# A change to a kernel

A Trainium2 kernel in raw Bass. Each change is traced through the code before it is run; then its result is given, and at the end why.

## The inputs

From the reference program:

~~~python
D_MODEL = 1024
BATCH = 1
SEQ = 256
DEPTH = 2
POOL_WINDOWS = (2, 4, 8, 16)
POOL_GROUP = 128
POOL_WIDTH = POOL_GROUP * len(POOL_WINDOWS)
ATTN_HEADS = 8
HEAD_DIM = 64
ATTN_WIDTH = ATTN_HEADS * HEAD_DIM
MOBA_BLOCK = 256
MOBA_TOPK = 3
Q_CHUNK = 64
RNN_BLOCKS = 10
RNN_BLOCK = 128
RNN_WIDTH = RNN_BLOCKS * RNN_BLOCK
RNN_CONV = 4
RG_C = 8.0
D_FF = 2816
FFN_CONV = 3
EPS = 1e-6
NEG_INF = -1e30
N_EVEN = (DEPTH + 1) // 2
N_ODD = DEPTH // 2
N_MIXERS = 2
N_SSD_LAYERS = (DEPTH + N_MIXERS - 1) // N_MIXERS
N_MLA_LAYERS = DEPTH // N_MIXERS
N_SUBLAYERS = 3
FFN_RES_WEIGHT = 0.5
NORM_EPS = 1e-6
SSD_EXPAND = 2
D_INNER = SSD_EXPAND * D_MODEL
SSD_HEAD_DIM = 64
SSD_HEADS = D_INNER // SSD_HEAD_DIM
SSD_GROUPS = 8
SSD_HEADS_PER_GROUP = SSD_HEADS // SSD_GROUPS
SSD_STATE = 128
SSD_CONV = 5
SSD_CHUNK = 128
SSD_CONV_CH = D_INNER + 2 * SSD_GROUPS * SSD_STATE
SSD_IN = D_INNER + SSD_CONV_CH + 2 * SSD_HEADS
SSD_NORM_GROUP = D_INNER // SSD_GROUPS
MLA_HEADS = 16
def setup_inputs(seed=0):
    out = dict(first_inputs(seed))
    for name, value in second_inputs(seed + 1).items():
        if name != "x":
            out[name + "_2"] = value
    return out
def setup_inputs(seed=0):
    import zlib
    import numpy as np
    out = dict(_drawn_inputs(seed))
    spreads = {}
    factors = {'pa_q_gain': 4.872,
     'pa_k_gain': 5.288,
     'rg_conv_b': 2.82,
     'rg_b_a': 8.0,
     'rg_b_x': 8.0,
     'ffn_conv_b': 4.939,
     'ssd_conv_b_2': 7.462,
     'ssd_d_2': 8.0,
     'ssd_norm_g_2': 3.054,
     'mla_q_norm_g_2': 8.0,
     'mla_kv_norm_g_2': 7.453,
     'mla_q_head_g_2': 8.0,
     'mla_k_head_g_2': 8.0}
    for name, (base, spread) in spreads.items():
        noise = np.random.default_rng([zlib.crc32(name.encode()), seed]).standard_normal(out[name].shape)
        drawn = base * np.exp(spread * noise) if base else spread * noise
        out[name] = jnp.asarray(drawn.astype(out[name].dtype))
    for name, factor in factors.items():
        out[name] = (out[name] * factor).astype(out[name].dtype)
    return out
~~~

## The kernel

This version passes the check below. Parts that the changes do not touch are left out, as marked.

~~~python
from contextlib import ExitStack
import numpy as np
import concourse.bass as bass
from concourse import mybir
F32 = mybir.dt.float32
F32R = mybir.dt.float32r
I32 = mybir.dt.int32
BF16 = mybir.dt.bfloat16
ALU = mybir.AluOpType
ACT = mybir.ActivationFunctionType
AX = mybir.AxisListType
P = 128
T = 256
D = 1024
KD = D // P
FF = 2816
KF = FF // P
# ... lines 18 to 23 left out
SSD_H, SSD_G = 32, 8
# ... lines 25 to 33 left out
STAGES = [("pa_in", 8), ("pa_out", 4), ("f0_up", 22), ("f0_down", 11),
# ... lines 35 to 39 left out
N0, _n = {}, 0
for _name, _s in STAGES:
    N0[_name] = _n
    _n += _s
NSLABS = _n
SLABS = dict(STAGES)
# ... lines 46 to 52 left out
RESID, SUMS, HID, _h = {}, {}, {}, 0
# ... lines 54 to 102 left out
MODS_PER = {"f0_down": 2, "f1_down": 2, "g00_up": 2, "g00_down": 2, "ssd_out": 2, "g01_up": 2, "g01_down": 2,
# ... lines 104 to 108 left out
        last = [first + s + 2 for s in range(3 if name == "ssd_out" else 0, slabs - 3)] if name.endswith(("down", "out")) else \
# ... lines 110 to 118 left out
SPLITS, HALVED = [], []
# ... lines 120 to 134 left out
    def link(self, ins):
        self.wait(self.put(ins))
# ... lines 137 to 143 left out
def build(nc, x, slabs, par, con, tab, small, cvec, pos, wmod, out):
    with ExitStack() as ctx:
# ... lines 146 to 149 left out
        def over(name, shape, dt, at):
            return nc.alloc_sbuf_tensor_at(name, shape, dt, offset=at)
# ... lines 152 to 157 left out
        hh_at = (nc.sbuf_base + 31) // 32 * 32
        hl_at = hh_at + KF * T * 4
        HHL = sb("HHL", [P, 2, KF, T], F32R)
        HH, HL = HHL[:, 0], HHL[:, 1]
        A1 = sb("A1", [P, 16, T])
        a2_at = (nc.sbuf_base + 31) // 32 * 32
        A2 = sb("A2", [P, 16, T])
        S = sb("S", [P, 4096])
# ... lines 166 to 171 left out
        MG = sb("MG", [P, 2 * 24])
# ... lines 173 to 175 left out
        tiny = sb("tiny", [P, 256])
# ... lines 177 to 185 left out
        XG = over("XG", [P, KD, T], F32, hl_at)
        XGS = over("XGS", [P, KD, T + 2], F32, hl_at)
        TAIL = 12 * T * 4
        GG = over("GG", [P, RNN, T], F32, hh_at + TAIL)
        IX = over("IX", [P, RNN, T], F32, hl_at + TAIL)
# ... lines 191 to 202 stand in the diff
        VT1 = A1[:, 10:14, :].rearrange("p (k a) t -> p k (a t)", k=2)
        VT2 = A2[:, 0:8, :].rearrange("p (k a) t -> p k (a t)", k=2)
        KR = A2[:, 9, :]
        LHL = HHL[:, :, 16:21, :]
        LH, LL = HH[:, 16:21, :], HL[:, 16:21, :]
        KPART, KVAR = A2[:, 10, :], A2[:, 11, :]
        KSPLIT = over("KSPLIT", [P, T], F32R, a2_at + 12 * T * 4)
        QSUM = A1[:, 6, :]
        PAD = 16
        UP = over("UP", [P, 3, 4, PAD + T], F32, hh_at)
        QKF = A1[:, 14, :]
# ... lines 214 to 216 left out
        bank = [psum[:, b, :] for b in range(8)]
# ... lines 218 to 237 left out
        def col(name, k=0, i=None, step=0):
            if name == "nmix0":
                return CN[:, CON["first_gain"] + k:CON["first_gain"] + k + 1]
            at = COL[name] + k
            return PAR[:, at:at + 1] if i is None else PAR[:, bass.ds(i * step + at, 1)]
# ... lines 243 to 246 left out
        ident, ones = con_mat("ident"), con_mat("ones")
        def head_window(i):
            at = CON["head_rows"] + 2 - 2 * (i // 4)
            return CN[:, at:at + 32]
# ... lines 251 to 258 stand in the diff
        def _(sp):
            front = CON["pair64"]
            sp.dma_start(CN[:, 0:front], con[:, 0:front]).then_inc(q["ident_loaded"], 16)
# ... lines 262 to 269 left out
            def load(k, n):
                if n - RAW in FIRST:
                    sp.wait_ge(q["slab_used"], n - RAW + 1)
                else:
                    sp.wait_ge(q["lo_ready"], 2 * (SPLITS[n - RAW] + 1))
# ... lines 275 to 294 left out
        def _(pe):
            mm = nc.tensor.matmul
            norms = [0]
            def three(dst, n, j, xh, xl, start):
                k = SPLITS[n] % SPLIT
                wh, wl = hi[:, k, j * P:(j + 1) * P], lo[:, k, j * P:(j + 1) * P]
                mm(dst, wh, xh, start=start, stop=False, skip_group_check=True)
                mm(dst, wh, xl, start=False, stop=False, skip_group_check=True)
                return mm(dst, wl, xh, start=False, stop=False, skip_group_check=True)
            def up_slab(stage, s, i=None):
# ... lines 305 to 309 left out
                for m in range(2):
                    pe.wait_ge(q["lo_ready"], plus(2 * SPLITS[n] + m + 1, i, 8))
# ... lines 312 to 314 left out
                last.then_inc(q["slab_used"], 1)
# ... lines 316 to 320 left out
            def ssd_slab(s, between=lambda: None):
                n = N0["ssd_in"] + s
                if s >= 4:
                    pe.wait_ge(*ssd_count(s - 4))
                for m in range(1 if SSD_KINDS[s] == "D" else 2):
                    if m:
                        between()
                    pe.wait_ge(q["lo_ready"], 2 * SPLITS[n] + (2 if SSD_KINDS[s] == "D" else m + 1))
                    for kt in range(KD):
                        last = three(bank[n % 4][:, m * T:(m + 1) * T], n, m * KD + kt,
                                     XH[:, kt, :], XL[:, kt, :], start=(m == 0 and kt == 0))
                last.then_inc(q["slab_used"], 1)
            def raw_slab(stage, dst, wide=T, bank_of_sums=3):
# ... lines 334 to 352 left out
                def spread():
                    pe.wait_ge(q["diag_ready"], k + 1)
                    mm(bank[4][:, 0:T], ones, R[:, 0:T], start=True, stop=True).then_inc(q["spread_ready"], 1)
# ... lines 356 to 408 left out
            def gated_slab(stage, s, i=None):
# ... lines 410 to 413 left out
                for m in range(2):
                    pe.wait_ge(q["lo_ready"], plus(2 * SPLITS[n] + m + 1, i, 8))
                    for kt in range(KD):
                        last = wide(n, s, m, kt, kt == 0)
                last.then_inc(q["slab_used"], 1)
# ... lines 419 to 424 left out
            def ffn_down(stage, up, freed_by):
                n, last_slab = N0[stage], SLABS[stage] - 1
                pe.wait_ge(q["h_ready"], HID[stage] + 1)
                pe.wait_ge(q["lo_ready"], 2 * SPLITS[n] + 2)
# ... lines 429 to 432 left out
                last.then_inc(q["slab_used"], 1)
                with pe.Fori(0, 2) as i:
                    for s in range(1, 5):
                        n = N0[stage] + s
                        pe.wait_ge(q["h_ready"], plus(HID[stage] + s + 1, i, 4))
                        for kk in range(2):
                            pe.wait_ge(q["lo_ready"], plus(2 * SPLITS[n] + kk + 1, i, 8))
# ... lines 440 to 442 left out
                        last.then_inc(q["slab_used"], 1)
                assert last_slab == 10
                for s in (9, 10):
                    n = N0[stage] + s
                    pe.wait_ge(q["h_ready"], HID[stage] + s + 1)
                    pe.wait_ge(q["lo_ready"], 2 * SPLITS[n] + 2)
# ... lines 449 to 459 left out
                    last.then_inc(q["slab_used"], 1)
# ... lines 461 to 477 left out
            def up_stage(stage, preps, bank_of_sums=3):
# ... lines 479 to 484 left out
                loops = SLABS[stage] // 4 - 1
# ... lines 486 to 490 left out
            def down_slab(stage, s, i=None):
                n = N0[stage] + s
                pe.wait_ge(q["h_ready"], plus(HID[stage] + s + 1, i, 4))
                for kk in range(2):
                    pe.wait_ge(q["lo_ready"], plus(2 * SPLITS[n] + kk + 1, i, 8))
                    for m in range(KD):
                        if i is None:
                            xh, xl = HH[:, 2 * s + kk, :], HL[:, 2 * s + kk, :]
                        else:
                            xh = HH[:, bass.ds(i * 8 + 2 * s + kk, 1), :].rearrange("p a t -> p (a t)")
                            xl = HL[:, bass.ds(i * 8 + 2 * s + kk, 1), :].rearrange("p a t -> p (a t)")
# ... lines 502 to 510 stand in the diff
                if loops:
# ... lines 512 to 518 stand in the diff
                s = SLABS[stage] - 1
                n = N0[stage] + s
                pe.wait_ge(q["h_ready"], HID[stage] + s + 1)
                pe.wait_ge(q["lo_ready"], 2 * SPLITS[n] + 2)
                for m in range(KD):
                    for kk in range(2):
                        last = three(bank[4 + m // 2][:, m % 2 * T:(m % 2 + 1) * T], n, kk * KD + m,
                                     HH[:, 2 * s + kk, :], HL[:, 2 * s + kk, :], start=False)
                    if m % 2 and m < KD - 1:
                        last.then_inc(q["pair_summed"], 1)
                last.then_inc(q["slab_used"], 1)
# ... lines 530 to 649 left out
            for n in (6, 7):
# ... lines 651 to 674 left out
                last.then_inc(q["slab_used"], 1)
# ... lines 676 to 693 left out
            for s in range(1, RNN):
# ... lines 695 to 702 left out
                else:
                    for m in range(2):
                        pe.wait_ge(q["lo_ready"], 2 * SPLITS[n] + m + 1)
# ... lines 706 to 708 left out
                    last.then_inc(q["slab_used"], 1)
# ... lines 710 to 731 left out
            def expo(h):
                if h >= 2:
                    pe.wait_ge(q["decay_made"], h - 1)
                b = 4 + 2 * (h % 2)
                for d in range(2):
                    sel = selr[:, 32 * d + h:32 * d + h + 1].to_broadcast([P, P])
                    mm(bank[b + d][:, 0:3 * P], sel, acr[:, :], start=True, stop=False, skip_group_check=True)
                    both = bank[b + d].rearrange("p (a t) -> p a t", a=4)[:, d:3:2 - d, :]
                    mask = maskr[:, d * P:(d + 1) * P].rearrange("p (a t) -> p a t", a=1).to_broadcast([P, 2, P])
                    mm(both, identr[:, :], mask, start=False, stop=False,
                       skip_group_check=True).then_inc(q["expo_ready"], 1)
            def cb(g):
                if g >= 2:
                    pe.wait_ge(q["mt_ready"], 4 * (g - 1))
# ... lines 746 to 752 left out
            for s in range(2, 25):
                if s == 3:
                    pe.wait_ge(q["raw_kept"], 5)
                if s == 24:
                    pe.wait_ge(q["cols_ready"], 1)
                    expo(0)
                    expo(1)
# ... lines 760 to 766 stand in the diff
                    r = 2 * (11, 12, 14, 15).index(s)
                    turn_x(r)
                    turn_x(r + 1)
                if s == 21:
                    turn_exponents()
            def group_sums(g):
                pe.wait_ge(q["ysq_folded"], g + 1)
                to = group_bank(g)
                for j in range(2):
                    at = g % 2 * 512 + j * P
                    last = mm(to[:, j:j + 1], S[:, at:at + P], ones[:, 0:1],
                              start=(j == 0), stop=(j == 1), skip_group_check=True)
                last.then_inc(q["ysum_ready"], 1)
# ... lines 780 to 794 stand in the diff
                        last = mm(bank[2 + pair % 2][row:row + 64, 0:T], XST[:, pair, j, row:row + 64],
                                  MT[2 * pair % 4 + row // 64][:, j * T:(j + 1) * T], start=(j == 0), stop=(j == 1),
                                  skip_group_check=True)
                last.then_inc(q["y_ready"], 1)
            for pair in range(16):
                if 0 < pair < 15:
                    expo(2 * pair + 2)
                if pair == 0:
# ... lines 803 to 829 stand in the diff
            paced_up(N0["mla_in"] + 1, 10)
            pe.wait_ge(q["row_kept"], norms[0])
            up_slab("mla_in", 2)
            def latent_sums():
                pe.wait_ge(q["lat_kept"], 3)
                pe.wait_ge(q["x_ready"], 82)
                for c, tiles in ((0, (0, 1, 2)), (2, (3, 4))):
                    for j in range(2):
                        for k in tiles:
                            mm(bank[1][:, c + j:c + j + 1], S[:, (k + 4) * T + j * P:(k + 4) * T + (j + 1) * P],
                               ones[:, 0:1], start=(c == 0 and j == 0 and k == 0), stop=False,
# ... lines 841 to 871 left out
            for s in range(4):
# ... lines 873 to 882 left out
                for m in range(4):
                    if m % 2 == 0:
                        pe.wait_ge(q["lo_ready"], 2 * SPLITS[n] + m // 2 + 1)
# ... lines 886 to 890 left out
                last.then_inc(q["slab_used"], 1)
# ... lines 892 to 899 left out
            for m in range(8):
                if m % 4 == 0:
                    pe.wait_ge(q["lo_ready"], 2 * SPLITS[n] + m // 4 + 1)
# ... lines 903 to 908 left out
                if m % 2:
                    last.then_inc(q["mk_made"] if m < 7 else q["slab_used"], 1)
# ... lines 911 to 1006 left out
            out_tiles(1, 1, *range(KD)).then_inc(q["slab_used"], 1)
# ... lines 1008 to 1012 left out
        def _(act):
            f = nc.scalar.activation
            def split_hi(n, i=None, ahead=False):
# ... lines 1016 to 1031 left out
            def down_stage(stage, between={}):
                loops = SLABS[stage] // 4 if SLABS[stage] > 8 and not between else 0
                if loops:
                    with act.Fori(0, loops) as i:
                        for s in range(4):
                            split_hi(N0[stage] + s + 2, i)
                for s in range(4 * loops, SLABS[stage] - 1):
                    split_hi(N0[stage] + s + 2)
                    if s in between:
                        between[s]()
            norms = [0]
            def norm(stage, gain=None, layer=0, shift=None, bank_of_sums=3, then=None):
# ... lines 1044 to 1052 left out
                def scaled(kt):
                    if shift is None:
                        f(XG[:, kt, :], X[:, kt, :], ACT.Copy, scale=col(gain, kt)).then_inc(q["xg_ready"], 1)
                    else:
                        f(XGS[:, kt, 0:T], X[:, kt, :], ACT.Copy,
                          scale=MG[:, at // 3 + kt:at // 3 + kt + 1]).then_inc(q["xg_ready"], 1)
# ... lines 1059 to 1112 left out
            def conv_ffn(stage, layer):
                def pair(p, i=None):
                    b = p % 2
                    for side in range(2):
# ... lines 1117 to 1126 left out
                        for m in range(2):
                            k = 2 * p + m + 22 * side
                            last = f(S[:, b * 1024 + side * 512 + m * T:b * 1024 + side * 512 + (m + 1) * T],
                                     source[:, m * T:(m + 1) * T], ACT.Identity,
                                     scale=col(f"fconv{layer}", 88 + k, i, 4),
# ... lines 1132 to 1180 left out
            def attention(done, heads, scale, scores, first, also, begun=None, first_keys=T, values=None, last=None):
                depth = 3 if begun is None else 5
                def exps(h):
                    act.wait_ge(q["shift_ready"], done + h + 1)
                    if h >= 4:
                        act.wait_ge(q["turn_ready"], done + h - 3)
                    t = h % 4 * 8
                    for j in range(2):
                        at, seen = h % 4 * 512 + j * T, T if j else first_keys
                        last = f(S[:, at:at + seen], scores(h, j)[:, 0:seen], ACT.Exp, scale=scale(h, j),
                                 bias=tiny[:, t + 2 + j:t + 3 + j], accum_out=tiny[:, t + 4 + j:t + 5 + j])
                    last.then_inc(q["exp_ready"], 1)
# ... lines 1193 to 1220 left out
            for s in range(8):
# ... lines 1222 to 1230 left out
                if s < 4:
                    f(S[:, s * 512:(s + 1) * 512], b[:, :], ACT.Square).then_inc(q["qk_kept"], 1)
                    f(A1[:, 2 * s:2 * s + 2, :], b[:, :].rearrange("p (a t) -> p a t", a=2), ACT.Copy,
                      scale=col("q_gain" if s < 2 else "k_gain")).then_inc(evacuated[s % 2], 1)
# ... lines 1235 to 1252 left out
            def pool_tiles(h):
                if h == 6:
                    act.wait_ge(q["pool_mixed"], 1)
                    for g in range(4):
                        f(XH[:, g, :], bank[6 + g // 2][:, g % 2 * T:(g % 2 + 1) * T], ACT.Copy,
                          scale=col("pool_scale", g)).then_inc(q["cat_hi"], 1)
# ... lines 1259 to 1290 left out
            for s in range(RNN):
# ... lines 1292 to 1296 left out
                if s:
                    act.wait_ge(q["slab_used"], n + 1)
# ... lines 1299 to 1301 left out
                if s < 5:
                    for m in range(2):
                        t = 2 * s + m
                        last = f(S[:, t * T:(t + 1) * T], source[:, m * T:(m + 1) * T], ACT.Identity,
                                 scale=col("rconv", 30 + t), bias=col("rconvb", t))
                    last.then_inc(q["lin_ready"], 1)
                elif s == 5:
                    f(GG[:, 0:2, :], bank[n % 4].rearrange("p (a t) -> p a t", a=2),
                      ACT.Copy).then_inc(q["rg_evacuated"], 1)
# ... lines 1311 to 1328 left out
            def high(u):
                act.wait_ge(q["rg_state"], u + 1)
                f(HH[:, 2 * u:2 * u + 2, :], GG[:, 2 * u:2 * u + 2, :], ACT.Copy).then_inc(q["rg_high"], 1)
# ... lines 1332 to 1337 left out
            act.wait_ge(q["slab_used"], N0["rg_in"] + 10)
# ... lines 1339 to 1355 left out
            def ssd_silu(c):
                act.wait_ge(q["conv_kept"], c + 1)
                at = 2 * (SSD_TILES[c] % 8)
                dst = (A2 if SSD_TILES[c] < 8 else XS)[:, at:at + 2, :]
                f(dst, S[:, c % 2 * 512:(c % 2 + 1) * 512].rearrange("p (a t) -> p a t", a=2),
                  ACT.Silu).then_inc(q["silu_ready"], 1)
            def keep_turned(r):
                act.wait_ge(q["xs_turn"], r + 1)
                f(XST[:, r // 2 * 4:r // 2 * 4 + 4, r % 2, :], bank[4 + r % 4].rearrange("p (a t) -> p a t", a=4),
                  ACT.Copy).then_inc(q["xs_turned"], 1)
            def exps(h):
# ... lines 1367 to 1373 stand in the diff
                f(E[:, 4, :], bank[b + 1][:, T:T + P], ACT.Exp, bias=cols[:, 0, 32 + h:33 + h])
                f(E[:, 2:6:3, :], bank[b + 1][:, 0:T].rearrange("p (a t) -> p a t", a=2), ACT.Exp,
                  bias=cols[:, 1, 32 + h:33 + h]).then_inc(q["decay_made"], 1)
            for s in range(25):
                n = N0["ssd_in"] + s
                if s < 23 and s != 9:
                    split_hi(n + 3 if 1 <= s <= 8 else n + 2)
                if s == 24:
                    act.wait_ge(q["cols_ready"], 1)
# ... lines 1383 to 1388 stand in the diff
                    shifts_kept(1)
                    split_hi(n + 3)
# ... lines 1391 to 1403 left out
                elif s == 24:
                    f(LAST_TANH, b[:, :], ACT.Tanh, scale=0.5)
                    f(A1[:, 14:16, :], b.rearrange("p (a t) -> p a t", a=2), ACT.Copy,
                      scale=0.5).then_inc(q["gate_kept"], 1)
# ... lines 1408 to 1414 left out
                if s == 17:
# ... lines 1416 to 1418 left out
                    f(S[0:64, 2304:2560], S[0:64, 2304:2560], ACT.Exp, scale=-1.0).then_inc(q["dt_z"], 1)
# ... lines 1420 to 1429 left out
                    ssd_silu(15)
            def group_squares(g):
# ... lines 1432 to 1459 stand in the diff
            down_stage("g01_down")
            act.wait_ge(q["mod_ready"], 4)
            norm("g10_up", None, 1, 0, then=ACT.Silu)
            gated_ffn("g10_up")
            down_stage("g10_down")
            act.wait_ge(q["mod_ready"], 5)
            norm("mla_in", None, 1, 24)
            for s in range(3):
# ... lines 1468 to 1470 left out
                act.wait_ge(q["slab_used"], n + 1)
# ... lines 1472 to 1477 left out
                for t in (2 * s, 2 * s + 1):
                    if t < 5:
                        f(LH[:, t, :], b[:, t % 2 * T:(t % 2 + 1) * T], ACT.Copy,
                          scale=col("mqn", t) if t < 3 else col("mkn", t - 3))
# ... lines 1482 to 1489 left out
            def rope_rows(odd):
# ... lines 1491 to 1493 left out
                f(KH[rows, odd:MLA_H:2, :],
                  KR[rows, :].rearrange("p (a t) -> p a t", a=1).to_broadcast([64, MLA_H // 2, T]),
                  ACT.Copy).then_inc(q["rope_laid"], 1)
            for u in range(8):
# ... lines 1498 to 1501 left out
                else:
                    act.wait_ge(q["slab_used"], n + 1)
# ... lines 1504 to 1511 left out
            def copy_keys(u):
                src = bank[(6, 0, 1, 2)[u]].rearrange("p (a t) -> p a t", a=2)
                for odd in range(2):
                    rows = slice(64 * odd, 64 * odd + 64)
                    last = f(KH[rows, 4 * u + odd:4 * u + odd + 3:2, :], src[rows], ACT.Copy,
                             scale=col("mk_nope")[rows])
                last.then_inc(q["mk_copied"], 1)
            for u in range(4):
                if u < 3:
                    act.wait_ge(q["mk_made"], u + 1)
                else:
                    act.wait_ge(q["slab_used"], N0["mla_ukv"] + 1)
# ... lines 1524 to 1533 left out
            for r in range(4):
                if r < 3:
                    act.wait_ge(q["mv_made"], r + 1)
                else:
                    act.wait_ge(q["slab_used"], N0["mla_ukv"] + 2)
                f(VT2[:, r % 2, r // 2 * 512:(r // 2 + 1) * 512], bank[3 + r][:, :], ACT.Copy,
                  scale=tiny[:, 122 + r % 2:123 + r % 2]).then_inc(q["mv_kept"], 1)
# ... lines 1541 to 1553 left out
        def _(dve):
            v = nc.vector
            step = Steps(dve, q["vec_steps"])
            stt = v.scalar_tensor_tensor
            def two(ap, a=2):
                return ap.rearrange("p (a t) -> p a t", a=a)
# ... lines 1560 to 1563 left out
            def split_lo(n, i=None, halves=(0, 1), ahead=False):
                if n in FIRST:
                    n += 1
                if n >= NSLABS or n - 2 in FIRST and not ahead:
                    return
                k = SPLITS[n]
                for h in halves:
                    dve.wait_ge(q["hi_ready"], plus(2 * k + h + 1, i, 8))
                    at = slice(h * HALF, (h + 1) * HALF)
                    v.tensor_tensor(lo[:, k % SPLIT, at], raw[:, n % RAW, at],
                                    hi[:, k % SPLIT, at].bitcast(F32), ALU.subtract).then_inc(q["lo_ready"], 1)
# ... lines 1575 to 1578 left out
            def down_stage(stage, between={}, mods=0):
                loops = SLABS[stage] // 4 if SLABS[stage] > 8 and not between and not mods else 0
                if loops:
                    with dve.Fori(0, loops) as i:
                        for s in range(4):
                            split_lo(N0[stage] + s + 2, i)
                for s in range(4 * loops, SLABS[stage] - 2):
                    split_lo(N0[stage] + s + 2)
                    if s in between:
                        between[s]()
                    if s < SLABS[stage] - 3:
                        modulation(mods)
            def fold_squares(k, tiles):
                for m in tiles:
                    if m < 6:
                        dve.wait_ge(q["squares_ready"], 8 * k + m + 2)
                        step.link(v.tensor_tensor(S[:, 0:2 * T], S[:, 0:2 * T], S[:, m * T:(m + 2) * T], ALU.add))
                        continue
                    step.link(v.tensor_tensor(S[:, 0:T], S[:, 0:T], S[:, T:2 * T], ALU.add))
                    for t in (6, 7):
                        dve.wait_ge(q["squares_ready"], 8 * k + t + 1)
                        last = v.tensor_tensor(S[:, 0:T], S[:, 0:T], S[:, t * T:(t + 1) * T], ALU.add)
                        if t == 6:
                            step.link(last)
                    last.then_inc(q["squares_folded"], 1)
# ... lines 1604 to 1691 left out
            def modulation(count):
                for n in range(units[0], min(units[0] + count, MODS)):
                    w = modw[:, n % MODW, :]
                    dve.wait_ge(mod_loaded[n % MODW], 16 * (n // MODW + 1))
                    if n == 0:
                        dve.wait_ge(q["cond_ready"], 1)
                    v.tensor_tensor_reduce(out=w, in0=w, in1=cond[:, :], scale=1.0, scalar=0.0, op0=ALU.mult,
                                           op1=ALU.add, accum_out=MOD[:, n:n + 1]).then_inc(q["mod_used"], 1)
                    if n % 24 == 23:
                        modulation_ready(n // 24)
                units[0] = min(units[0] + count, MODS)
# ... lines 1703 to 1716 left out
                v.tensor_tensor(hl, two(buf), hh.bitcast(F32), ALU.subtract).then_inc(q["h_ready"], 1)
# ... lines 1718 to 2067 left out
                    dve.wait_ge(q["col_turn"], 1)
                    v.tensor_copy(cols[:, 0:2, :],
                                  bank[4][:, 0:128].rearrange("p (a t) -> p a t", a=2)).then_inc(q["cols_ready"], 1)
# ... lines 2071 to 2094 stand in the diff
                dve.wait_ge(q["yh_ready"], g + 1)
# ... lines 2096 to 2161 stand in the diff
            down_stage("g01_down", mods=MODS_PER["g01_down"])
            residual("g01_down", 16)
            norm("g10_up", 24, 72)
            gated_ffn("g10_up", mods=MODS_PER["g10_up"])
            down_stage("g10_down", mods=MODS_PER["g10_down"])
            residual("g10_down", 24)
            norm("mla_in", 32, 96)
            for s in range(3):
# ... lines 2170 to 2178 left out
                for t in (2 * s, 2 * s + 1):
# ... lines 2180 to 2186 left out
                    else:
                        v.tensor_tensor(A1[:, 5, :], src, CS[:, :], ALU.mult).then_inc(q["pe_scaled"], 1)
# ... lines 2189 to 2265 left out
        def _(pool):
# ... lines 2267 to 2272 left out
            pool.dma_start(A2[:, 0:12, :].rearrange("p a t -> p (a t)"), small).then_inc(q["late_loaded"], 16)
            pool.dma_start(A2[:, 12:16, :].rearrange("p a t -> p (a t)"), tab[:, 0:4 * T]).then_inc(q["late_loaded"], 16)
# ... lines 2275 to 2293 left out
            def group_factors(k, columns, to):
                pool.wait_ge(q["ysum_kept"], k)
                step.link(g.tensor_scalar(columns, columns, 1.0 / 256, EPS, ALU.mult, ALU.add))
                g.tensor_tensor(to, columns, HALVES[:, 0:columns.shape[1]], ALU.pow).then_inc(q["yroot_ready"], 1)
            def fold_squares(first, last):
                for gi in range(first, last):
                    pool.wait_ge(q["ysq_ready"], gi + 1)
                    at = gi % 2 * 512
# ... lines 2302 to 2313 stand in the diff
    m = w.shape[1] // P
    t = w.reshape(KD, P, m, P).transpose(2, 1, 0, 3).reshape(m // 2, 2, P, KD * P)
# ... lines 2316 to 2433 left out
~~~

## The check

Each version is built for the chip and then run in the instruction-level simulator with its race detector on. The run must end, and the outputs must be finite and agree with the reference within bounds. A version can fail by a data race, a semaphore race, a deadlock, NaN or inf, wrong values, a read of memory that it has not written, or a refusal by the build. The simulator fills memory that was never written with NaN and refuses most reads of bytes that still belong to an earlier tile.

## Change 1, to the kernel above

~~~diff
--- before.py
+++ after.py
@@ -191,12 +191,12 @@
         TH = over("TH", [P, RNN, T], F32, hl_at)
         XS = over("XS", [P, 16, T], F32, hh_at)
         XST = over("XST", [P, 16, 2, P], F32, hl_at)
-        EX = [over(f"EX{k}", [P, 6, P], F32, at + 16 * T * 4 + k // 2 * 6 * P * 4)
-              for k, at in enumerate((hh_at, hl_at, hh_at, hl_at))]
+        EX2 = [over(f"EX{k}", [P, 2, 6, P], F32, at + 16 * T * 4) for k, at in enumerate((hh_at, hl_at))]
         QH = over("QH", [P, MLA_H, T], F32, hh_at)
         KH = over("KH", [P, MLA_H, T], F32, hl_at)
         LAST_TANH, HALVES = S[:, 3584:4096], tiny[:, 240:252]
         MT = [S[:, at:at + 512] for at in (1024, 1536, 2560, 3072)]
+        MT2 = [S[:, at:at + 1024].rearrange("p (h c) -> p h c", h=2) for at in (1024, 2560)]
         SW = A2[:, 0:12, :].rearrange("p a (b c) -> p (a b) c", c=P)
         INV = A2[:, 12:16, :]
         DIST = A1[:, 8:10, :].rearrange("p a t -> p (a t)")
@@ -251,8 +251,11 @@
         def up_count(name, s):
             return evacuated[s % 2], (EV0, OD0)[s % 2][name] + s // 2 + 1
         def group_bank(g):
-            at = T + 2 * (g == SSD_G - 1)
-            return bank[2 if g < SSD_G - 2 else 3][:, at:at + 2]
+            at = T + 2 * max(g - 5, 0)
+            return bank[2 if g < 5 else 3][:, at:at + 2]
+        def spread_bank(g):
+            b = (3, 2, 0, 1, 2, 0, 1, 2)[g]
+            return bank[b][:, T:2 * T] if g < 2 else bank[b][:, 0:T]
         def ssd_count(s):
             return (q["conv_kept"], SSD_CONV[s] + 1) if s in SSD_CONV else (q["gate_kept"], SSD_GATE[s] + 1)
         @block.sync
@@ -502,9 +505,9 @@
                         last = three(bank[4 + m // 2][:, m % 2 * T:(m % 2 + 1) * T], n, kk * KD + m,
                                      xh, xl, start=False)
                 return last.then_inc(q["slab_used"], 1)
-            def down_stage(stage, before=None):
+            def down_stage(stage, before=None, begun=0):
                 pe.wait_ge(q["h_ready"], HID[stage] + 1)
-                for b in range(4, 8):
+                for b in range(8 if begun else 4, 8):
                     mm(bank[b][:, 0:2], zero[:, :], zero[:, 0:2], start=True, stop=False,
                        skip_group_check=True)
                 loops = SLABS[stage] // 4 if SLABS[stage] > 8 else 0
@@ -512,7 +515,7 @@
                     with pe.Fori(0, loops) as i:
                         for s in range(4):
                             down_slab(stage, s, i)
-                for s in range(4 * loops, SLABS[stage] - 1):
+                for s in range(4 * loops + begun, SLABS[stage] - 1):
                     if before is not None:
                         before(s)
                     down_slab(stage, s)
@@ -760,7 +763,7 @@
                     pe.wait_ge(q["silu_ready"], 16)
                     pe.wait_ge(*ssd_count(22))
                     cb(0)
-                    ssd_slab(s, lambda: expo(2))
+                    ssd_slab(s, lambda: (expo(2), expo(3)))
                 else:
                     ssd_slab(s)
                 if s in (11, 12, 14, 15):
@@ -780,15 +783,19 @@
             def spread(g):
                 pe.wait_ge(q["ydiag_ready"], g + 1)
                 if g >= 4:
-                    pe.wait_ge(q["yn_ready"], g - 3)
-                mm(bank[g % 4][:, 0:T], ones, A2[:, g, :], start=True, stop=True).then_inc(q["yspread_ready"], 1)
+                    pe.wait_ge(q["yn_ready"], g - 2)
+                mm(spread_bank(g), ones, A2[:, g, :], start=True, stop=True).then_inc(q["yspread_ready"], 1)
             def outputs(pair):
                 if pair < 2:
                     pe.wait_ge(*ssd_count((24, 21)[pair]))
                 else:
                     pe.wait_ge(q["yz_ready"], pair - 1)
-                if pair % 2 == 0 and pair >= 4:
+                if pair in (11, 14):
+                    spread(pair // 14)
+                if pair % 2 == 0 and 4 <= pair < 14:
                     group_sums((pair - 4) // 2)
+                if pair == 15:
+                    group_sums(5)
                 pe.wait_ge(q["mt_ready"], 2 * pair + 2)
                 for j in range(2):
                     for row in (0, 64):
@@ -803,27 +810,36 @@
                     pe.wait_ge(*ssd_count(23))
                 if pair % 2 == 0 and pair < 14:
                     cb(pair // 2 + 1)
-                if pair < 15:
+                if 0 < pair < 15:
                     expo(2 * pair + 3)
-                if pair == 15:
-                    spread(0)
                 if pair:
                     outputs(pair - 1)
-            outputs(15)
-            spread(1)
             def ssd_rest(s):
                 if s == 1:
+                    spread(2)
+                    spread(3)
+                if s == 2:
                     pe.wait_ge(q["yz_ready"], 16)
-                    for g in range(2, 6):
-                        spread(g)
-                    group_sums(SSD_G - 2)
-                    group_sums(SSD_G - 1)
-                if s == 3:
-                    spread(6)
-                if s == 4:
-                    spread(7)
+                    group_sums(6)
+                    group_sums(7)
+                    spread(4)
+                if s >= 3 and s < 6:
+                    spread(s + 2)
+            def first_output(ms):
+                n = N0["ssd_out"]
+                for m in ms:
+                    for kk in range(2):
+                        last = three(bank[4 + m // 2][:, m % 2 * T:(m % 2 + 1) * T], n, kk * KD + m,
+                                     HH[:, kk, :], HL[:, kk, :], start=(m % 2 == 0 and kk == 0))
+                return last
+            pe.wait_ge(q["decay_made"], SSD_H - 1)
+            pe.wait_ge(q["h_ready"], HID["ssd_out"] + 1)
+            pe.wait_ge(q["lo_ready"], 2 * SPLITS[N0["ssd_out"]] + 2)
+            first_output(range(0, 4))
+            outputs(15)
             pe.wait_ge(q["decay_made"], SSD_H)
-            down_stage("ssd_out", ssd_rest)
+            first_output(range(4, KD)).then_inc(q["slab_used"], 1)
+            down_stage("ssd_out", ssd_rest, begun=1)
             gated_stage("g01_up", 8)
             gated_stage("g10_up", 9)
             raw_slab("mla_in", lambda m: bank[m][:, 0:T + 2], T + 2)
@@ -1367,7 +1383,7 @@
                 act.wait_ge(q["expo_ready"], 2 * h + 1)
                 if h >= 4:
                     act.wait_ge(q["mt_ready"], h - 3)
-                b, E = 4 + 2 * (h % 2), EX[h % 4]
+                b, E = 4 + 2 * (h % 2), EX2[h // 2 % 2][:, h % 2]
                 f(E[:, 0:2, :].rearrange("p a t -> p (a t)"), bank[b][:, 0:T], ACT.Exp, bias=cols[:, 0, h:h + 1])
                 f(E[:, 3, :], bank[b][:, T:T + P], ACT.Exp, bias=cols[:, 1, h:h + 1])
                 act.wait_ge(q["expo_ready"], 2 * h + 2)
@@ -1383,6 +1399,8 @@
                     exps(0)
                     exps(1)
                     split_hi(N0["ssd_out"])
+                    exps(2)
+                    exps(3)
                 act.wait_ge(q["slab_used"], n + 1)
                 b = bank[n % 4]
                 if s == 0:
@@ -1432,28 +1450,37 @@
                 act.wait_ge(q["yz_ready"], 2 * g + 2)
                 f(S[:, g % 2 * 512:(g % 2 + 1) * 512].rearrange("p (a t) -> p a t", a=2),
                   A1[:, 2 * g:2 * g + 2, :], ACT.Square).then_inc(q["ysq_ready"], 1)
-            for h in range(2, SSD_H):
-                exps(h)
-                if h % 4 == 3 and h >= 7:
-                    group_squares((h - 7) // 4)
             def round_y(g):
                 act.wait_ge(q["yn_ready"], g + 1)
                 f(HH[:, 2 * g:2 * g + 2, :], A1[:, 2 * g:2 * g + 2, :], ACT.Copy).then_inc(q["yh_ready"], 1)
-            round_y(0)
+            def diagonals(k):
+                act.wait_ge(q["yroot_ready"], k + 1)
+                for g in (2 * k, 2 * k + 1):
+                    for j in range(2):
+                        last = f(A2[:, g, j * P:(j + 1) * P], ident, ACT.Copy,
+                                 scale=tiny[:, 96 + 2 * g + j:97 + 2 * g + j])
+                    last.then_inc(q["ydiag_ready"], 1)
+            for h in range(4, SSD_H):
+                exps(h)
+                if h % 4 == 0 and h >= 8:
+                    group_squares((h - 8) // 4)
+                if h in (19, 26):
+                    diagonals(h // 26)
+                if h == 28:
+                    round_y(0)
             split_hi(N0["ssd_out"] + 1)
+            group_squares(SSD_G - 2)
             round_y(1)
             group_squares(SSD_G - 1)
+            diagonals(2)
             round_y(2)
-            split_hi(N0["ssd_out"] + 2)
-            round_y(3)
-            round_y(4)
-            split_hi(N0["ssd_out"] + 3)
-            round_y(5)
-            round_y(6)
-            split_hi(N0["ssd_out"] + 4)
-            round_y(7)
-            for s in range(3, SLABS["ssd_out"] - 1):
-                split_hi(N0["ssd_out"] + s + 2)
+            for g in range(2, SSD_G - 1):
+                split_hi(N0["ssd_out"] + g)
+                if g == 4:
+                    diagonals(3)
+                round_y(g + 1)
+            split_hi(N0["ssd_out"] + 7)
+            split_hi(N0["ssd_out"] + 8)
             act.wait_ge(q["mod_ready"], 3)
             norm("g01_up", None, 0, 48, then=ACT.Silu)
             gated_ffn("g01_up")
@@ -2071,24 +2098,21 @@
             def gate_y(pair):
                 t = S[:, 2048 + pair % 2 * T:2048 + (pair % 2 + 1) * T]
                 dve.wait_ge(q["y_ready"], pair + 1)
-                if pair % 2 == 0 and pair >= 4:
-                    g = (pair - 4) // 2
+                if pair % 2 == 0 and 4 <= pair < 14 or pair == 15:
+                    g = min((pair - 4) // 2, 5)
                     dve.wait_ge(q["ysum_ready"], g + 1)
                     kept = v.tensor_copy(tiny[:, 64 + 2 * g:66 + 2 * g], group_bank(g))
-                    if g in (1, 5):
+                    if g % 2:
                         kept.then_inc(q["ysum_kept"], 1)
+                if pair == 11:
+                    scale_group(0)
                 step.link(stt(out=t, in0=XS[:, pair, :], scalar=col("skip", pair),
                               in1=bank[2 + pair % 2][:, 0:T], op0=ALU.mult, op1=ALU.add))
                 v.tensor_tensor(A1[:, pair, :], A1[:, pair, :], t, ALU.mult).then_inc(q["yz_ready"], 1)
-            def diagonal(g):
-                for j in range(2):
-                    last = v.tensor_scalar(A2[:, g, j * P:(j + 1) * P], ident,
-                                           tiny[:, 96 + 2 * g + j:97 + 2 * g + j], None, ALU.mult)
-                last.then_inc(q["ydiag_ready"], 1)
             def scale_group(g):
                 dve.wait_ge(q["yspread_ready"], g + 1)
                 for k in (2 * g, 2 * g + 1):
-                    last = stt(out=A1[:, k, :], in0=A1[:, k, :], scalar=col("snorm", k), in1=bank[g % 4][:, 0:T],
+                    last = stt(out=A1[:, k, :], in0=A1[:, k, :], scalar=col("snorm", k), in1=spread_bank(g),
                                op0=ALU.mult, op1=ALU.mult)
                 last.then_inc(q["yn_ready"], 1)
             def group_rest(g):
@@ -2096,66 +2120,44 @@
                 v.tensor_tensor(HL[:, 2 * g:2 * g + 2, :], A1[:, 2 * g:2 * g + 2, :],
                                 HH[:, 2 * g:2 * g + 2, :].bitcast(F32), ALU.subtract).then_inc(q["h_ready"], 1)
             dve.wait_ge(q["cols_ready"], 1)
-            for h in range(SSD_H):
-                E, g = EX[h % 4], h // 4
+            for pair in range(16):
+                E, g, h = EX2[pair % 2], pair // 2, 2 * pair + 1
                 dve.wait_ge(q["decay_made"], h + 1)
-                step.link(v.tensor_tensor(E[:, 0:4:3, :], E[:, 0:4:3, :], E[:, 4:6, :], ALU.add))
-                if h % 4 == 0:
+                step.link(v.tensor_tensor(E[:, :, 0:4:3, :], E[:, :, 0:4:3, :], E[:, :, 4:6, :], ALU.add))
+                if pair % 2 == 0:
                     dve.wait_ge(q["cb_ready"], g + 1)
-                if h >= 4:
-                    dve.wait_ge(q["y_ready"], (h - 4) // 2 + 1)
-                v.tensor_tensor(MT[h % 4].rearrange("p (j t) -> p j t", j=2),
-                                E[:, 0:4, :].rearrange("p (j a) t -> p j (a t)", j=2),
-                                two(bank[g % 2][:, :]), ALU.mult).then_inc(q["mt_ready"], 1)
-                if h % 2 and 3 <= h < 31:
-                    gate_y(h // 2 - 1)
-                if h == 1:
+                if pair >= 2:
+                    dve.wait_ge(q["y_ready"], pair - 1)
+                v.tensor_tensor(MT2[pair % 2], E[:, :, 0:4, :].rearrange("p h b t -> p h (b t)"),
+                                bank[g % 2].rearrange("p (a c) -> p a c", a=1).to_broadcast([P, 2, 512]),
+                                ALU.mult).then_inc(q["mt_ready"], 2)
+                if 1 <= pair < 15:
+                    gate_y(pair - 1)
+                if pair == 0:
                     split_lo(N0["ssd_out"])
-                if h == 4:
+                if pair == 3:
                     dve.wait_ge(*ssd_count(24))
                     step.link(stt(out=A1[:, 14:16, :], in0=two(LAST_TANH), scalar=1.0, in1=A1[:, 14:16, :],
                                   op0=ALU.add, op1=ALU.mult))
-                if h == 28:
-                    dve.wait_ge(q["yroot_ready"], 1)
-                    diagonal(0)
-                    diagonal(1)
-                if h == 30:
-                    scale_group(0)
-            group_rest(0)
+                if pair == 14:
+                    group_rest(0)
             gate_y(14)
+            scale_group(1)
+            group_rest(1)
             gate_y(15)
-            scale_group(1)
-            dve.wait_ge(q["yroot_ready"], 2)
-            diagonal(2)
-            diagonal(3)
-            group_rest(1)
             split_lo(N0["ssd_out"] + 1)
-            diagonal(4)
-            diagonal(5)
             scale_group(2)
-            dve.wait_ge(q["ysum_ready"], 8)
-            v.tensor_copy(tiny[:, 76:80], bank[3][:, T:T + 4]).then_inc(q["ysum_kept"], 1)
-            scale_group(3)
-            group_rest(2)
-            split_lo(N0["ssd_out"] + 2)
-            group_rest(3)
-            dve.wait_ge(q["yroot_ready"], 3)
-            diagonal(6)
-            diagonal(7)
-            scale_group(4)
-            group_rest(4)
-            scale_group(5)
-            split_lo(N0["ssd_out"] + 3)
-            group_rest(5)
-            scale_group(6)
-            group_rest(6)
-            split_lo(N0["ssd_out"] + 4)
-            scale_group(7)
+            for g in range(2, SSD_G - 1):
+                split_lo(N0["ssd_out"] + g)
+                group_rest(g)
+                scale_group(g + 1)
+                if g == 3:
+                    dve.wait_ge(q["ysum_ready"], 8)
+                    v.tensor_copy(tiny[:, 76:80], bank[3][:, T + 2:T + 6]).then_inc(q["ysum_kept"], 1)
+                if g >= 5:
+                    modulation(MODS_PER["ssd_out"])
+            split_lo(N0["ssd_out"] + 7)
             group_rest(7)
-            for s in range(3, SLABS["ssd_out"] - 2):
-                split_lo(N0["ssd_out"] + s + 2)
-                if s < SLABS["ssd_out"] - 3:
-                    modulation(MODS_PER["ssd_out"])
             residual("ssd_out", 8)
             norm("g01_up", 16, 48)
             gated_ffn("g01_up", mods=MODS_PER["g01_up"])
@@ -2302,12 +2304,9 @@
                     g.tensor_tensor(S[:, at:at + T], S[:, at:at + T], S[:, at + T:at + 2 * T],
                                     ALU.add).then_inc(q["ysq_folded"], 1)
             step.link(g.memset(HALVES, -0.5))
-            fold_squares(0, 2)
-            group_factors(1, tiny[:, 64:68], tiny[:, 96:100])
-            fold_squares(2, 6)
-            group_factors(2, tiny[:, 68:76], tiny[:, 100:108])
-            fold_squares(6, 8)
-            group_factors(3, tiny[:, 76:80], tiny[:, 108:112])
+            for k in range(4):
+                fold_squares(2 * k, 2 * k + 2)
+                group_factors(k + 1, tiny[:, 64 + 4 * k:68 + 4 * k], tiny[:, 96 + 4 * k:100 + 4 * k])
 def _feature_cols(a):
     return np.ascontiguousarray(a).reshape(-1, P).T
 def _up_slabs(w):
~~~

### Trace

1. Hunks in order.
 - `EX2`, two [P,2,6,P] buffers at HH and HL tile 16; `MT2`, views of S 1024:2048 and 2560:3584.
 - `group_bank`, `spread_bank`: columns T and up in banks 2 and 3, plus banks 0, 1, 2.
 - PE `down_stage(begun)`.
 - PE slab 24 issues `expo(2), expo(3)`.
 - PE `spread`/`outputs`: new `yn_ready` wait, spreads at pairs 11 and 14, sums of group 5 at pair 15.
 - PE tail: `first_output` in banks 4 to 7, `ssd_rest` rearranged.
 - ACT: `exps` indexing, `exps(2)`, `exps(3)` early, `diagonals` taken over from DVE, new tail order.
 - DVE: per-pair loop, `mt_ready` += 2, `gate_y` with copies and `scale_group(0)`, new tail.
 - Pool: four equal rounds of fold and factors.

2. Space of `EX2`. Tile 16 starts at 16\*256\*4 = 16384 bytes; one buffer is 2\*6\*128\*4 = 6144; the end is 22528 = 22\*1024, exactly the size of HH. The bytes are those of the four old EX buffers. Heads 1 and 3 use the upper parts earlier than before; whether an unprinted name still lives there at slab 24 is in left-out lines.

3. Names of MT. `MT2[0]` h=0 is 1024 and h=1 is 1536; `MT2[1]` gives 2560 and 3072. `outputs` reads `MT[2 * pair % 4 + row // 64]`: the same bytes. `S[2560:]` may now be written before slab 24 ends. LAST_TANH begins at 3584 and the t buffers end at 2560, so the printed users are disjoint.

4. Are the operands legal? `E[:, :, 0:4:3, :]` has free dims (768,2),(384,2),(1,128); `E[:, :, 4:6, :]` has (768,2),(128,2),(1,128). The Trainium skill's VectorE operand page gives `tensor_tensor` three 3-D patterns, and an operand's partitions are carried apart from its step pairs, so three free dims fit. The product takes [P,2,512] with bank broadcast at step 0: one PSUM input. The product of column (j a t) with bank column is the old pairing.

5. Slot reuse of E. `exps(4)` waits `mt_ready` 1; pair 0 takes it from 0 to 2, after both heads. `exps(6)` waits 3, met at 4 by pair 1. Last: `exps(31)` waits 28, met by pair 13, which used the same slot. DVE pair p waits `decay_made` 2p+2. `cb(g)` waits 4(g-1), an even count reached after pair 2g-3. MT2 reuse waits `y_ready` pair-1, so outputs(pair-2) has completed. An increment of 2 on a compute semaphore: waits are all `>=`, and no wait needs an odd value exactly. A rule against 2 is not evident; the overview's "by 1" sits beside DMA's fixed 16 and leaves a small risk.

6. Does slab 24 deadlock? PE: expo(0), expo(1), cb(0), first half, expo(2) needs `decay_made` 1, expo(3) needs 2. ACT supplies both by exps(0), exps(1) before waiting for slab 24. ACT exps(2), exps(3) then need `expo_ready` 8, issued before the second half. In the pair loop, pair 0 issues no expo, pair 1 issues 4 and 5, pair 14 issues 30 and 31. Each head occurs once.

7. Squares and sums. group_squares(g) runs at h = 8+4g for g 0..5. It overwrites the buffer of g-2, read by group_sums(g-2) in outputs(2g); the wait `yz_ready` 2g+2 implies it. Group 5 is summed at outputs(15), and group_squares(7) waits `yz_ready` 16, which follows gate_y(15) and its `ysum_ready` 6. Copies go at pairs 4,6,8,10,12 (g 0..4) and 15 (g 5), with `ysum_kept` 1, 2, 3 at pairs 6, 10, 15; the late copy of 76:80 gives 4. Pool wants 1..4.

8. Does `diagonals(0)` at h=19 wait on something ACT has still to do? It needs yroot 1, which needs `ysum_kept` 1 in gate_y(6), at DVE pair 7 (heads 14, 15), and squares 0 and 1 at h 8 and 12. All precede. `diagonals(1)` at h=26 needs gate_y(10), DVE pair 11 (heads 22, 23), and squares 3 at h=20. A2 tiles 0..3 may be inputs of `cb`; its operand lines are left out. With group g in tile g or 8+g, tiles 0..3 were last read by cb(3), long finished through the mt and y chain.

9. Bank collisions, by bank. Bank 3: spread(0) in outputs(11) follows `yz_ready` 10, so gate_y(9) has left it. gate_y(11) reads it after `y_ready` 12, and outputs(13) waits `yz_ready` 12, after scale_group(0). outputs(15) and group_sums(5) wait 14. Groups 6 and 7 wait 16, and go to T+2..T+5, the columns copied to tiny 76:80.
 Bank 2: group 4 was copied in gate_y(12), and spread(1) waits `yz_ready` 13. scale_group(1) reads it after outputs(14). spread(4) waits `yn_ready` 2 and follows `yz_ready` 16. spread(7) waits `yn_ready` 5, so scale_group(4) is done.
 Banks 0, 1: spread(2), spread(3) follow outputs(15), which waited `mt_ready` 32. spread(5) waits `yn_ready` 3, spread(6) waits 4: the readers of 0 and 1.

10. `first_output`. Even heads use banks 4, 5 and odd heads 6, 7. `decay_made` 31 frees 4, 5; m 0..3 lands there. `decay_made` 32 frees 6, 7. Is m odd right without a start? The Trainium skill's PSUM page says a starting matmul clears bits over the whole 2 KiB bank on the quadrants it writes, so m odd overwrites its clear columns, then adds. Data of m even keeps its bits set only in its own columns. `slab_used` rises once for slab 0, and `begun=1` skips both the zero starts and slab 0 (8 slabs, no loop).

11. Inputs of slab 0: `h_ready` +1 from group_rest(0) at DVE pair 14, needing `yh_ready` 1 from round_y(0) at h=28, needing scale_group(0) in gate_y(11), which needs spread(0) and diagonals(0). ACT's group_squares(5) at h=28 needs yz 12, DVE pair 12. No cycle. HH 0:2 overwrites XS pairs 0, 1, whose gates are finished; HL 0:2 overwrites XST pairs 0, 1, read by outputs(0), (1), already complete. group_rest(1) before gate_y(15) touches only XST 2, 3.

12. Tail by hand. DVE: gate_y(14), scale 1, group_rest(1) (ACT round_y(1) comes before its wait for yz 16), gate_y(15), split_lo +1, scale 2 (spread 2 at s=1, diagonal from h=26). ACT: squares 7, diagonals(2) after `ysum_kept` 3, round_y(2), split_hi +2 after slab 0. PE s=2: sums 6, 7, spread 4, slab 2 after group_rest(2). DVE g=3: scale 4, then copy gives `ysum_kept` 4; ACT g=4 takes diagonals(3). PE s=3,4,5 gives spreads 5, 6, 7, for scale 5, 6, 7 at g=4, 5, 6. group_rest(7) ends it. split_hi covers +1..+8 and split_lo +1..+7, as before, with two modulations after +5 and +6, as before.

13. Late gate: `pair == 3` finishes A1[14:16] before gate_y(14) reads it. `diagonals` on ACT uses Copy with a [P,1] scale, a form already in the kernel. `ydiag_ready` rises in order 1..8 from one engine.

14. Weighing: no printed line yields a fault. The riskiest new access is `first_output` into banks 4 and 5 while ACT may still read 6 and 7; it closes on `pe.wait_ge(q["decay_made"], SSD_H - 1)`. The residual risks are the earlier writes of the upper EX parts and S 2560:, against names in left-out lines, and the increment by 2. Forecast: it passes.

Verdict before the run: it passes the check (chance of passing: 83 in 100).

### Result

The version passed the check. It also gave the right result on a Trainium2 chip.

## Why change 1 passed

A near version deadlocked:

~~~text
DeadlockException: Deadlock detected!
simulate(): machine quiescent with 17 timeline(s) still parked — deadlock:
  Core 0: ACT waits for DVE, DVE waits for ACT.
  The program has branches, so an instruction said to be still to come may never run.
  Core 0: ACT is stuck at I-12109 (Activation, kernel.py:1443): yn_ready (Sem207) is 0 and must be >= 1. DVE I-15762 (TensorScalarPtr, kernel.py:2094) wou
~~~

From that version to this one (the hunks that bear on the fault; 7 others are left out):

~~~diff
--- before.py
+++ after.py
@@ -1435,27 +1451,35 @@
                 f(S[:, g % 2 * 512:(g % 2 + 1) * 512].rearrange("p (a t) -> p a t", a=2),
                   A1[:, 2 * g:2 * g + 2, :], ACT.Square).then_inc(q["ysq_ready"], 1)
+            def round_y(g):
+                act.wait_ge(q["yn_ready"], g + 1)
+                f(HH[:, 2 * g:2 * g + 2, :], A1[:, 2 * g:2 * g + 2, :], ACT.Copy).then_inc(q["yh_ready"], 1)
+            def diagonals(k):
+                act.wait_ge(q["yroot_ready"], k + 1)
+                for g in (2 * k, 2 * k + 1):
+                    for j in range(2):
+                        last = f(A2[:, g, j * P:(j + 1) * P], ident, ACT.Copy,
+                                 scale=tiny[:, 96 + 2 * g + j:97 + 2 * g + j])
+                    last.then_inc(q["ydiag_ready"], 1)
             for h in range(4, SSD_H):
                 exps(h)
                 if h % 4 == 0 and h >= 8:
                     group_squares((h - 8) // 4)
-            def round_y(g):
-                act.wait_ge(q["yn_ready"], g + 1)
-                f(HH[:, 2 * g:2 * g + 2, :], A1[:, 2 * g:2 * g + 2, :], ACT.Copy).then_inc(q["yh_ready"], 1)
-            round_y(0)
+                if h in (19, 26):
+                    diagonals(h // 26)
+                if h == 28:
+                    round_y(0)
             split_hi(N0["ssd_out"] + 1)
+            group_squares(SSD_G - 2)
             round_y(1)
-            group_squares(SSD_G - 2)
             group_squares(SSD_G - 1)
+            diagonals(2)
             round_y(2)
-            split_hi(N0["ssd_out"] + 2)
-            round_y(3)
-            round_y(4)
-            split_hi(N0["ssd_out"] + 3)
-            round_y(5)
-            round_y(6)
-            split_hi(N0["ssd_out"] + 4)
-            round_y(7)
-            for s in range(3, SLABS["ssd_out"] - 1):
-                split_hi(N0["ssd_out"] + s + 2)
+            for g in range(2, SSD_G - 1):
+                split_hi(N0["ssd_out"] + g)
+                if g == 4:
+                    diagonals(3)
+                round_y(g + 1)
+            split_hi(N0["ssd_out"] + 7)
+            split_hi(N0["ssd_out"] + 8)
             act.wait_ge(q["mod_ready"], 3)
             norm("g01_up", None, 0, 48, then=ACT.Silu)
@@ -2075,22 +2099,19 @@
                 t = S[:, 2048 + pair % 2 * T:2048 + (pair % 2 + 1) * T]
                 dve.wait_ge(q["y_ready"], pair + 1)
-                if pair % 2 == 0 and pair >= 4:
-                    g = (pair - 4) // 2
+                if pair % 2 == 0 and 4 <= pair < 14 or pair == 15:
+                    g = min((pair - 4) // 2, 5)
                     dve.wait_ge(q["ysum_ready"], g + 1)
                     kept = v.tensor_copy(tiny[:, 64 + 2 * g:66 + 2 * g], group_bank(g))
-                    if g in (1, 5):
+                    if g % 2:
                         kept.then_inc(q["ysum_kept"], 1)
+                if pair == 11:
+                    scale_group(0)
                 step.link(stt(out=t, in0=XS[:, pair, :], scalar=col("skip", pair),
                               in1=bank[2 + pair % 2][:, 0:T], op0=ALU.mult, op1=ALU.add))
                 v.tensor_tensor(A1[:, pair, :], A1[:, pair, :], t, ALU.mult).then_inc(q["yz_ready"], 1)
-            def diagonal(g):
-                for j in range(2):
-                    last = v.tensor_scalar(A2[:, g, j * P:(j + 1) * P], ident,
-                                           tiny[:, 96 + 2 * g + j:97 + 2 * g + j], None, ALU.mult)
-                last.then_inc(q["ydiag_ready"], 1)
             def scale_group(g):
                 dve.wait_ge(q["yspread_ready"], g + 1)
                 for k in (2 * g, 2 * g + 1):
-                    last = stt(out=A1[:, k, :], in0=A1[:, k, :], scalar=col("snorm", k), in1=bank[g % 4][:, 0:T],
+                    last = stt(out=A1[:, k, :], in0=A1[:, k, :], scalar=col("snorm", k), in1=spread_bank(g),
                                op0=ALU.mult, op1=ALU.mult)
                 last.then_inc(q["yn_ready"], 1)
@@ -2119,45 +2140,23 @@
                     step.link(stt(out=A1[:, 14:16, :], in0=two(LAST_TANH), scalar=1.0, in1=A1[:, 14:16, :],
                                   op0=ALU.add, op1=ALU.mult))
-                if h == 28:
-                    dve.wait_ge(q["yroot_ready"], 1)
-                    diagonal(0)
-                    diagonal(1)
-                if h == 30:
-                    scale_group(0)
-            group_rest(0)
+                if pair == 14:
+                    group_rest(0)
             gate_y(14)
+            scale_group(1)
+            group_rest(1)
             gate_y(15)
-            scale_group(1)
-            dve.wait_ge(q["yroot_ready"], 2)
-            diagonal(2)
-            diagonal(3)
-            group_rest(1)
             split_lo(N0["ssd_out"] + 1)
-            diagonal(4)
-            diagonal(5)
             scale_group(2)
-            dve.wait_ge(q["ysum_ready"], 8)
-            v.tensor_copy(tiny[:, 76:80], bank[3][:, T:T + 4]).then_inc(q["ysum_kept"], 1)
-            scale_group(3)
-            group_rest(2)
-            split_lo(N0["ssd_out"] + 2)
-            group_rest(3)
-            dve.wait_ge(q["yroot_ready"], 3)
-            diagonal(6)
-            diagonal(7)
-            scale_group(4)
-            group_rest(4)
-            scale_group(5)
-            split_lo(N0["ssd_out"] + 3)
-            group_rest(5)
-            scale_group(6)
-            group_rest(6)
-            split_lo(N0["ssd_out"] + 4)
-            scale_group(7)
+            for g in range(2, SSD_G - 1):
+                split_lo(N0["ssd_out"] + g)
+                group_rest(g)
+                scale_group(g + 1)
+                if g == 3:
+                    dve.wait_ge(q["ysum_ready"], 8)
+                    v.tensor_copy(tiny[:, 76:80], bank[3][:, T + 2:T + 6]).then_inc(q["ysum_kept"], 1)
+                if g >= 5:
+                    modulation(MODS_PER["ssd_out"])
+            split_lo(N0["ssd_out"] + 7)
             group_rest(7)
-            for s in range(3, SLABS["ssd_out"] - 2):
-                split_lo(N0["ssd_out"] + s + 2)
-                if s < SLABS["ssd_out"] - 3:
-                    modulation(MODS_PER["ssd_out"])
             residual("ssd_out", 8)
             norm("g01_up", 16, 48)
~~~

The easiest place to break was moving DVE from a per-head to a per-pair loop. There `E, g, h = EX2[pair % 2], pair // 2, 2 * pair + 1` makes h always odd. The near version kept `if h == 28:` with `diagonal(0)`, `diagonal(1)`, and `if h == 30:` with `scale_group(0)`, so none of the three was ever issued. After the loop its DVE met `group_rest(0)`, which waits for `yh_ready` 1. Only ACT's `round_y(0)` gives that, and it waits for `yn_ready` 1. The message shows this wait at 0 and names DVE and ACT as waiting on each other. It is cut off before DVE's own wait, so `group_rest(0)` is the likely place. I-15762 is likely an stt of a later `scale_group`, queued behind it.

In the passing version `if pair == 11:` inside `gate_y` issues `scale_group(0)`. ACT issues `diagonals` at `if h in (19, 26):`, in `for h in range(4, SSD_H):`, which visits every head from 4 to 31, odd and even. `outputs(11)` issues `spread(0)`. So `yn_ready` reaches 1 at DVE's pair 12 (heads 24, 25), before ACT's `round_y(0)` after head 28 and DVE's `group_rest(0)` at pair 14. The rule comes from the code: a wait needs an increment that is issued and does not stand behind that wait.

The trace in hindsight. The forecast was right. Step 11 decided it: it followed `group_rest(0)` back through `round_y(0)`, `scale_group(0)` in gate_y(11), spread(0) and diagonals(0), and found no cycle. Step 8 supplied the yroot part. The trace did not remark that h on DVE is now always odd, though it tested the sites that replaced the dead conditions. Steps 2 and 3 left names in unprinted lines open, and step 8 assumed a tile layout for `cb`, whose operands are left out. The pass settles these for the simulator, along with the increment of 2 in step 5; the right result on the chip is evidence of its own.

To carry over. When a loop over heads becomes a loop over pairs, evaluate each kept condition on the old index for the values it now takes. For each semaphore whose increment sat under such a condition, find the trip that now issues it and check that it comes before the waits.
